# A change to a kernel

A Trainium2 kernel in raw Bass. Each change is traced through the code before it is run; then its result is given, and at the end why.

## The inputs

From the reference program:

~~~python
D_MODEL = 1024
BATCH = 1
SEQ = 512
DEPTH = 1
PLE_DIM = 256
D_FF = 2816
EPS = 1e-6
MLA_HEADS = 8
MLA_Q_RANK = 256
MLA_KV_RANK = 256
MLA_NOPE = 64
MLA_ROPE = 32
MLA_V = 64
ROPE_THETA = 10000.0
Q_BLOCK = 128
ML_HEADS = 4
ML_QK = 64
ML_V = 128
ML_CHUNK = 128
CONV_W = 5
N_DIR = 2
MLA_OUT = MLA_HEADS * MLA_V
ML_OUT = ML_HEADS * ML_V
IN_SPLITS = (MLA_Q_RANK, MLA_KV_RANK, MLA_ROPE, ML_HEADS * ML_QK, ML_HEADS * ML_QK, ML_OUT,
             N_DIR * ML_HEADS, N_DIR * ML_HEADS, ML_OUT, 2 * D_MODEL)
IN_WIDTH = sum(IN_SPLITS)
kernel_name = 'hybrid_mla_mlstm_macaron_encoder'
~~~

The reference program's inputs, by name, type and shape:

~~~text
x: float32 [1, 512, 1024]
p: float32 [1, 1, 512, 256]
positions: int32 [1, 512]
ffn1_pre_norm: float32 [1, 1024]
ffn1_post_norm: float32 [1, 1024]
ffn1_w_gate: float32 [1, 1024, 2816]
ffn1_w_up: float32 [1, 1024, 2816]
ffn1_w_down: float32 [1, 2816, 1024]
mix_pre_norm: float32 [1, 1024]
mix_post_norm: float32 [1, 1024]
w_in: float32 [1, 1024, 4144]
mla_q_norm: float32 [1, 256]
mla_kv_norm: float32 [1, 256]
mla_w_uq: float32 [1, 256, 768]
mla_w_uk: float32 [1, 256, 512]
mla_w_uv: float32 [1, 256, 512]
ml_conv_w: float32 [1, 5, 512]
ml_conv_b: float32 [1, 512]
ml_i_bias: float32 [1, 2, 4]
ml_f_bias: float32 [1, 2, 4]
ml_head_norm: float32 [1, 512]
w_branch_mla: float32 [1, 512, 1024]
w_branch_ml: float32 [1, 512, 1024]
w_out: float32 [1, 1024, 1024]
ffn2_pre_norm: float32 [1, 1024]
ffn2_post_norm: float32 [1, 1024]
ffn2_w_gate: float32 [1, 1024, 2816]
ffn2_w_up: float32 [1, 1024, 2816]
ffn2_w_down: float32 [1, 2816, 1024]
ple_pre_norm: float32 [1, 1024]
ple_post_norm: float32 [1, 1024]
ple_w_proj: float32 [1, 256, 1024]
ple_w_gate: float32 [1, 1024, 1024]
~~~

## The kernel

This version passes the check below. Parts that the changes do not touch are left out, as marked.

~~~python
from contextlib import ExitStack
import numpy as np
import concourse.bass as bass
from concourse import mybir
ALU = mybir.AluOpType
ACT = mybir.ActivationFunctionType
AX = mybir.AxisListType
F32 = mybir.dt.float32
F32R = mybir.dt.float32r
I32 = mybir.dt.int32
P = 128
S = 512
D = 1024
KD = D // P
TB = S // P
F = 2816
KF = F // P
PLE = 256
EPS = 1e-6
# ... lines 20 to 25 left out
RING = 4
CH = 1024
# ... lines 28 to 30 left out
C_MV = C_MK + MLH * MLQK
C_I = C_MV + MLH * MLV
C_F = C_I + 2 * MLH
# ... lines 34 to 40 stand in the diff
MQK = SPC + 1
UQ = MQK + 4
UK = UQ + 2
# ... lines 44 to 51 left out
EPA = WO + 8
UP2 = EPA + 1
DN2 = UP2 + UPN
# ... lines 55 to 66 left out
YBANK = [4, 5, 6, 7, 0, 1, 2, 3]
# ... lines 68 to 71 left out
E_CHUNK, E_BANKS = {2: EPA, 3: EPB}, [5, 6, 7, 3]
E_SPLIT = {2: (0, 3, 14, 24), 3: (0, 0, 12, 24)}
def loaded_totals():
# ... lines 75 to 80 stand in the diff
LOADED = loaded_totals()
def program(nc, w, const, out):
    ctx = ExitStack()
    with ctx:
        block_build(nc, w, const, out, ctx)
def block_build(nc, w, const, out, ctx):
# ... lines 87 to 99 left out
    v_hi = sb("v_hi", [P, KD, S], F32R)
    v_lo = sb("v_lo", [P, KD, S], F32R)
    w_raw = sb("w_raw", [P, RING, CH])
    w_hi = sb("w_hi", [P, RING, CH], F32R)
    w_lo = sb("w_lo", [P, RING, CH], F32R)
    r_b = sb("r_b", [P, S])
    sqacc = sb("sqacc", [P, S])
    scratch = sb("scratch", [P, 4, S])
    A0 = cursor[0]
    KB = 1024
    assert A0 % 2048 == 0
    ident = at("ident", [P, P], F32, A0 + 97 * KB)
# ... lines 112 to 119 stand in the diff
    vec_rows = ar("vec_rows", [P, P], 20)
    pos_i = ar("pos_i", [P, S], 94, I32)
# ... lines 122 to 159 left out
    B = [ctx.enter_context(nc.psum_tensor(f"bank{i}", [P, S], F32)) for i in range(8)]
    used = [0]
    def scol(n):
        a = used[0]
        used[0] += n
        assert used[0] <= 288
        return small[:, a:a + n]
    nw = [scol(16) for _ in range(4)]
    r1c = scol(4)
# ... lines 169 to 172 left out
    nb = scol(4)
    sums = scol(32)
    rsum = scol(4)
    halfpost = scol(16)
    decb = scol(16)
    den = scol(8)
    hsq = scol(16)
    hrs = scol(16)
    ifb = scol(2)
    sel = scol(2)
# ... lines 183 to 188 stand in the diff
    w_hi_done, w_lo_done, w_used = sem("w_hi_done"), sem("w_lo_done"), sem("w_used")
    consts_in, p_in = sem("consts_in"), sem("p_in")
    CONSTS = 16 * (len(VEC_ROWS) + 1)
    pool_step, dve_step, act_step = sem("pool_step"), sem("dve_step"), sem("act_step")
    pool_made, vecs_T, cols_ready = sem("pool_made"), sem("vecs_T"), sem("cols_ready")
    gains_in = sem("gains_in")
    X_PARTS = [(0, 2), (2, 4), (4, 6), (6, 8)]
    x_in = [sem(f"x_in{i}") for i in range(len(X_PARTS))]
    w0_second, w_hi_half, w_lo_half = sem("w0_second"), sem("w_hi_half"), sem("w_lo_half")
    ang_ready, cs_ready = sem("ang_ready"), sem("cs_ready")
    out_stored = sem("out_stored")
    m_out, Mb_in = sem("m_out"), [sem(f"Mb_in{d}") for d in range(2)]
    e_dram = nc.dram_tensor("e_rows", (P, 4, S), F32, kind="Internal").ap()
    m_dram = nc.dram_tensor("m_rows", (2, MLH, S), F32, kind="Internal").ap()
    class Signals(dict):
        def __init__(self, prefix):
            super().__init__()
            self.prefix = prefix
        def __missing__(self, name):
            self[name] = sem(f"{self.prefix}_{name}")
            return self[name]
    class Boundary:
        signals = Signals("boundary")
        PER = {"y_ready": (8, 7, 1, 7, 0), "y_copied": (0, 8, 8, 8, 0), "ysq_act": (0, 8, 8, 8, 8),
# ... lines 213 to 216 left out
        def __init__(self, n):
            self.n = n
        def __getitem__(self, name):
            return self.signals[name]
        def wait(self, eng, name, value):
            eng.wait_ge(self.signals[name], sum(self.PER[name][:self.n]) + value)
    bs = [Boundary(n) for n in range(5)]
    def three(o, ws, a_hi, a_lo, start, stop):
        whi, wlo = ws
        nc.tensor.matmul(o, whi, a_hi, start=start, stop=False)
        nc.tensor.matmul(o, whi, a_lo, start=False, stop=False)
        return nc.tensor.matmul(o, wlo, a_hi, start=False, stop=stop)
    def three_tm(o, ws, a_hi, a_lo, start, stop):
        whi, wlo = ws
        nc.tensor.matmul(o, a_hi, whi, start=start, stop=False)
        nc.tensor.matmul(o, a_hi, wlo, start=False, stop=False)
        return nc.tensor.matmul(o, a_lo, whi, start=False, stop=stop)
# ... lines 234 to 252 stand in the diff
        c = slice(512 * a, 512 * a + 512)
        sp.dma_start(w_raw[:, 0, c].rearrange("p (k c) -> p k c", k=2),
                     w["ffn1_w_gate"][0, 256 * a:256 * a + 256, 0:256].rearrange("(k p) c -> p k c", p=P)
                     ).then_inc(w_loaded[0] if a == 0 else w0_second, 16)
    def half_hi(act, n, a):
        c = slice(512 * a, 512 * a + 512)
        act.wait_ge(w_loaded[n], 16)
        if n == 0 and a == 1:
            act.wait_ge(w0_second, 16)
        nc.scalar.activation(w_hi[:, n, c], w_raw[:, n, c], ACT.Copy).then_inc(w_hi_half if a == 0 else w_hi_done, 1)
        hi_next[0] = n + a
    def half_lo(dve, n, a):
        c = slice(512 * a, 512 * a + 512)
        dve.wait_ge(w_hi_half if a == 0 else w_hi_done, n + 1)
        nc.vector.tensor_tensor(w_lo[:, n, c], w_raw[:, n, c], w_hi[:, n, c].bitcast(F32),
                                ALU.subtract).then_inc(w_lo_half if a == 0 else w_lo_done, 1)
        lo_next[0] = n + a
    hi_next, lo_next = [0], [0]
    def hi_upto(act, n):
        while hi_next[0] <= min(n, CHUNKS - 1):
            split_hi(act, hi_next[0])
            hi_next[0] += 1
    def lo_upto(dve, n):
        while lo_next[0] <= min(n, CHUNKS - 1):
            split_lo(dve, lo_next[0])
            lo_next[0] += 1
    def act_after(act, n):
        hi_upto(act, n + 3)
        act.wait_ge(w_used, n + 1)
    def dve_after(dve, n):
        lo_upto(dve, n + 3)
        dve.wait_ge(w_used, n + 1)
    dn, an, pn = [0], [0], [0]
    def dlink(dve, ins):
        dn[0] += 1
        ins.then_inc(dve_step, 1)
        dve.wait_ge(dve_step, dn[0])
# ... lines 290 to 292 left out
        act.wait_ge(act_step, an[0])
    def plink(pool, ins):
# ... lines 295 to 303 stand in the diff
        for k in range(3):
            dlink(dve, nc.vector.scalar_tensor_tensor(t, y, -0.5, y, ALU.mult, ALU.mult))
            dlink(dve, nc.vector.tensor_tensor(u, t, x, ALU.mult))
            last = nc.vector.scalar_tensor_tensor(dst if k == 2 else y, u, 1.5, y, ALU.add, ALU.mult)
            if k < 2:
                dlink(dve, last)
        return last
    def root_act(act, n):
        bs[n].wait(act, "r1_ready", 1)
# ... lines 313 to 321 stand in the diff
        dlink(dve, nc.vector.tensor_tensor(u, t, x, ALU.mult))
        return nc.vector.scalar_tensor_tensor(dst, u, 1.5, y, ALU.add, ALU.mult)
    def col(name, m):
        c = VEC[name] + m
        return cols[:, c:c + 1]
    def bcast_rows(o, c):
        for tb in range(TB):
            last = nc.tensor.matmul(o[:, tb * P:(tb + 1) * P], c[:, tb:tb + 1].broadcast_to([P, P]), ident[:],
# ... lines 330 to 336 left out
    def y_squares_pool(pool, n, p):
        b = bs[n]
        b.wait(pool, "ysq_act", p + 1)
        if p == 0:
            nc.gpsimd.tensor_copy(sqacc[:], scratch[:, 0, :]).then_inc(b["y_acc"], 1)
# ... lines 342 to 344 left out
    def y_sum(pe, n, p, first=False, last=False):
        b = bs[n]
        if p < ADDED[n]:
            b.wait(pe, "y_acc", ADDED[n])
            src = sqacc[:]
        else:
            b.wait(pe, "ysq_act", p + 1)
            src = scratch[:, p % 4, :]
# ... lines 353 to 360 left out
    def boundary_pe(pe, n):
# ... lines 362 to 366 left out
        y_sum(pe, n, 7, last=True)
# ... lines 368 to 372 left out
        b.wait(pe, "r1_ready", 2 if n == 1 else 1)
        b.wait(pe, "y_copied", KD)
        bcast_rows(B[R1_BANK], r1c).then_inc(b["r1b_ready"], 1)
# ... lines 376 to 379 left out
    def y_copy_dve(dve, n, p, ready):
        ready(dve, p)
        bs[n].wait(dve, "ysq_act", p + 1)
        nc.vector.tensor_copy(ys[:, p, :], ybank(p)).then_inc(bs[n]["y_copied"], 1)
    def y_square_act(act, n, p, ready):
        b = bs[n]
# ... lines 386 to 388 left out
        nc.scalar.activation(scratch[:, p % 4, :], ybank(p), ACT.Square).then_inc(b["ysq_act"], 1)
    def post_norm_dve(dve, n):
# ... lines 391 to 399 stand in the diff
    def h_tile_psum_dve(dve, n, m, post):
        b = bs[n]
# ... lines 402 to 406 left out
        nc.vector.scalar_tensor_tensor(h_bank(m), ys[:, m, :], post(m), B[R1_BANK][:], ALU.mult,
                                       ALU.mult).then_inc(b["t_ready"], 1)
        b.wait(dve, "t_ready", m + 1)
        nc.vector.tensor_tensor(h_bank(m), h_bank(m), h[:, m, :], ALU.add).then_inc(b["h_ready"], 1)
    def v_lo_psum_dve(dve, n, m, pre):
        b = bs[n]
        b.wait(dve, "h_kept", m + 1)
        nc.vector.scalar_tensor_tensor(v_lo[:, m, :], h_bank(m), pre(m), v_hi[:, m, :].bitcast(F32),
                                       ALU.mult, ALU.subtract).then_inc(b["v_ready"], 1)
    def boundary_dve(dve, n, post, pre, N):
# ... lines 417 to 419 left out
        bs[n].wait(dve, "r1b_ready", 1)
# ... lines 421 to 429 left out
    def v_tiles_psum_act(act, n, pre, N=None):
        b = bs[n]
        for m in range(KD):
            if n >= 2 and m == 2:
                hi_upto(act, N + 3)
            b.wait(act, "h_ready", m + 1)
            nc.scalar.activation(v_hi[:, m, :], h_bank(m), ACT.Copy, scale=pre(m)).then_inc(b["vhi_ready"], 1)
            nc.scalar.activation(h[:, m, :], h_bank(m), ACT.Copy).then_inc(b["h_kept"], 1)
            if n >= 2 and m == 0:
                e_act(act, n, 3)
            if m >= 4:
# ... lines 441 to 447 stand in the diff
            if m == 0:
                nc.gpsimd.tensor_copy(sqacc[:], scratch[:, 0, :]).then_inc(b["h_acc"], 1)
# ... lines 450 to 455 stand in the diff
            for j in js:
                if n == 0 and j < 2 and k == 0:
                    pe.wait_ge(w_lo_half, j + 1)
                elif k % 4 == (2 if n == 0 and j < 2 else 0):
                    pe.wait_ge(w_lo_done, N + j + 1)
            b.wait(pe, "vhi_ready", k + 1)
            for j in js:
                for f in range(2):
                    c = (k % 4) * 256 + f * P
                    o, (whi, wlo) = B[4 + 2 * (j % 2) + f], wv(N + j, c, c + P)
# ... lines 466 to 468 left out
            for j in js:
# ... lines 470 to 473 left out
                if k % 4 == 3:
                    last.then_inc(w_used, 1)
# ... lines 476 to 499 left out
        b.wait(pe, "h_acc", KD)
# ... lines 501 to 507 left out
    def lead_dve(dve, n, N):
        b = bs[n]
# ... lines 510 to 532 stand in the diff
            for j in range(loaded, 4):
                if N + j >= RING:
                    sp.wait_ge(w_lo_done, N + j - RING + 1)
# ... lines 536 to 593 stand in the diff
                        if k == tail[0]:
# ... lines 595 to 682 stand in the diff
        return lambda m: col(name, m)
    def ybank(p):
        return B[YBANK[p]][:]
    ms = Signals("mix")
    w_in = w["w_in"]
    def sp_chunk(sp, n, pieces):
        if n >= RING:
            sp.wait_ge(w_lo_done, n - RING + 1)
        for dst, src in pieces:
            sp.dma_start(dst, src).then_inc(w_loaded[n % RING], 16)
# ... lines 693 to 700 left out
    def mixer_sp(sp):
# ... lines 702 to 737 left out
        for j in range(8):
            g, half = (j % 2, j // 2) if j < 4 else (j // 2, j % 2)
# ... lines 740 to 748 left out
    def e_stored_act(act):
# ... lines 750 to 756 left out
        for kk in range(4):
# ... lines 758 to 781 left out
    def mixer_pe(pe):
# ... lines 783 to 868 left out
        for s in range(STEPS + 4):
            if s < STEPS:
                scores(s)
            if s >= 4:
# ... lines 873 to 875 left out
                c, kk = (s - 4) // 4, s % 4
# ... lines 877 to 942 left out
        for u in range(8):
# ... lines 944 to 952 left out
            first, final = u < 2, u >= 6
# ... lines 954 to 1000 left out
        for j in range(8):
            g, half = (j % 2, j // 2) if j < 4 else (j // 2, j % 2)
# ... lines 1003 to 1022 left out
    def conv_tap(dve, i):
# ... lines 1024 to 1026 left out
        src = conv_in[:, ct, j:j + S]
# ... lines 1028 to 1038 left out
    def mixer_dve(dve):
# ... lines 1040 to 1064 left out
        t0, t1 = scratch[:, 0, :], scratch[:, 1, :]
# ... lines 1066 to 1278 left out
    def mixer_act(act):
# ... lines 1280 to 1349 left out
        for d in range(2):
            act.wait_ge(ms["RQ_T"], d + 1)
            src = B[2 + d][:].rearrange("p (c q r) -> p c q r", c=4, q=4)
# ... lines 1353 to 1358 left out
        for d in range(2):
            for par in range(2):
                r = slice(64 * par, 64 * par + 64)
                src = B[3][r, 32 * d:32 * d + 32].rearrange("p (c r) -> p c r", c=4)[:, :, 4 * d + par:4 * d + par + 3:2]
# ... lines 1363 to 1464 left out
    def e_products_pe(pe, n, stretch):
# ... lines 1466 to 1469 left out
        for i in range(E_SPLIT[n][stretch], E_SPLIT[n][stretch + 1]):
            q, k, part = i // 6, i // 3 % 2, i % 3
            c = k * 512 + q * P
            whi, wlo = wv(chunk, c, c + P)
# ... lines 1474 to 1640 left out
    def vec_src(name):
        src = w[name][0]
        return src.rearrange("j (m p) -> (j m) p", p=P) if name == "ml_conv_w" else src.rearrange("(m p) -> m p", p=P)
    @block.sync
    def _(sp):
# ... lines 1646 to 1666 left out
        for j in range(8):
            half, g = (j // 2, j % 2) if j < 4 else (j % 2, j // 2)
            if j == 4:
                sp.wait_ge(p_in, 80)
                sp.wait_ge(w_used, DN2 + KF)
                sp.dma_start(e_sb[:, 0:4, :], e_dram).then_inc(p_in, 16)
            cols4(sp, PG + j, w["ple_w_gate"], half, 256 * g)
        for a in range(2):
            for tb in range(TB):
                sp.wait_ge(ps["o_out"], 4 * a + tb + 1)
                c = slice(512 * a, 512 * a + 512)
# ... lines 1678 to 1680 left out
    def _(pool):
        nc.gpsimd.memset(sqacc[:, 0:P], 1.0).then_inc(pool_made, 1)
        nc.gpsimd.memset(ones[:], 1.0).then_inc(pool_made, 1)
# ... lines 1684 to 1690 stand in the diff
        bs[1].wait(pool, "y_sum", 1)
        plink(pool, nc.gpsimd.memset(maskbig[:], 0.0))
        for d in range(2):
            sgn = 1 if d == 0 else -1
            nc.gpsimd.affine_select(out=maskbig[:, d, :], in_=maskbig[:, d, :], compare_op=ALU.is_ge, fill=BIG, base=0,
                                    pattern=[[sgn, P]], channel_multiplier=-sgn).then_inc(pool_made, 1)
# ... lines 1697 to 1703 stand in the diff
        gate_pool(pool)
    @block.vector
    def _(dve):
        b = bs[0]
        def x_tile(m):
            b.wait(dve, "vhi_ready", m + 1)
            nc.vector.scalar_tensor_tensor(v_lo[:, m, :], B[XBANK[m]][:], col("ffn1_pre_norm", m),
                                           v_hi[:, m, :].bitcast(F32), ALU.mult, ALU.subtract).then_inc(b["v_ready"], 1)
# ... lines 1712 to 1750 left out
        f1[2](dve, rope_angles, nope_ones)
        for p in range(KD):
            y_copy_dve(dve, 1, p, f1[4])
        boundary_dve(dve, 1, half_post(0), gain("mix_pre_norm"), CQ)
        mixer_dve(dve)
        for p in range(KD):
            if p == 4:
# ... lines 1758 to 1764 stand in the diff
        gate_dve(dve)
    @block.scalar
    def _(act):
        act.dma_start(vec_rows[0:8, :], vec_src("ffn1_pre_norm")).then_inc(gains_in, 16)
        act.wait_ge(pool_made, 2)
        nc.scalar.activation(sums[:, 0:1], ones[:, 0:1], ACT.Square)
        b = bs[0]
        def x_hi(m):
            b.wait(act, "y_ready", m + 1)
            nc.scalar.activation(v_hi[:, m, :], B[XBANK[m]][:], ACT.Copy, scale=col("ffn1_pre_norm", m)).then_inc(b["vhi_ready"], 1)
        def x_square(m):
            b.wait(act, "h_ready", m + 1)
            if m >= 4:
                b.wait(act, "h_acc", m - 3)
            nc.scalar.activation(scratch[:, m % 4, :], h[:, m, :], ACT.Square).then_inc(b["hsq_ready"], 1)
# ... lines 1780 to 1881 left out
~~~

## The check

Each version is built for the chip and then run in the instruction-level simulator with its race detector on. The run must end, and the outputs must be finite and agree with the reference within bounds. A version can fail by a data race, a semaphore race, a deadlock, NaN or inf, wrong values, a read of memory that it has not written, or a refusal by the build. The simulator fills memory that was never written with NaN and refuses most reads of bytes that still belong to an earlier tile. The race detector takes semaphore waits and drains, with what follows from them, as order. Queue order serves between TensorE's matmuls and transposes, except in the row-tile case below; on another engine it does not order a compute instruction's write after an earlier compute instruction's read, whatever the distance. It also counts as data races, when nothing orders them, two engines on one PSUM bank and 32-partition quadrant, reads included; two matmuls from different row tiles of one tiling mode into one bank and quadrant; and two Pool instructions in which different Q7 cores both read or both write the same 16 partitions, the cores being counted from each operand's start partition. A wait on an engine's compute instruction covers its earlier compute instructions. Most reads of SBUF or PSUM bytes last written under another tensor's name are refused, padding included.

## Change 1, to the kernel above

~~~diff
--- before.py
+++ after.py
@@ -34,7 +34,9 @@
 C_MO = C_F + 2 * MLH
 C_G = C_MO + MLH * MLV
 UP1 = 0
-UPN = 4 * (F // 256)
+LEADS = 2
+NI = F // 256
+UPN = 4 * LEADS
 DN1 = UP1 + UPN
 CQ = DN1 + KF
 SPC = CQ + 4
@@ -75,6 +77,8 @@
     dmas = {SPC: 5, UQ: 6, UQ + 1: 6}
     slot, out = [0] * RING, []
     for n in range(CHUNKS):
+        if n in (DN1, DN2):
+            slot = [a + 16 * (NI - LEADS) for a in slot]
         slot[n % RING] += 16 * dmas.get(n, 1)
         out.append(slot[n % RING])
     return out
@@ -112,8 +116,12 @@
     assert A0 + 97 * KB + 512 <= nc.sbuf_usable_end, (A0, nc.sbuf_usable_end)
     def ar(name, shape, kb, dt=F32):
         return at(name, shape, dt, A0 + int(kb * KB))
-    prod_hi = ar("prod_hi", [P, KF, S], 0, F32R)
-    prod_lo = ar("prod_lo", [P, KF, S], 44, F32R)
+    prod = ar("prod", [P, KF, S], 0)
+    vraw = ar("vraw", [P, KD, S], 28)
+    T_hi = ar("T_hi", [P, 4, 4, 256], 44, F32R)
+    T_lo = ar("T_lo", [P, 4, 4, 256], 60, F32R)
+    wsum = ar("wsum", [P, 4, 4, P], 76)
+    T1_raw = ar("T1_raw", [P, 4, 256], 84)
     ys = ar("ys", [P, KD, S], 0)
     tbuf = ar("tbuf", [P, 2, S], 90)
     x_tm = ar("x_tm", [P, TB, D], 0)
@@ -183,6 +191,7 @@
     mc = [scol(4), scol(4)]
     dcy = [scol(4), scol(4)]
     D8 = [scol(32), scol(32)]
+    epsr = scol(4)
     def sem(name):
         return ctx.enter_context(nc.semaphore(name))
     w_loaded = [sem(f"w_loaded{s}") for s in range(RING)]
@@ -234,19 +243,22 @@
     def wv(n, a, b):
         s = n % RING
         return w_hi[:, s, a:b], w_lo[:, s, a:b]
-    def split_hi(act, n, it=0):
+    hi_free = {}
+    def split_hi(act, n):
         if n >= CHUNKS:
             return
         s = n % RING
-        act.wait_ge(w_loaded[s], LOADED[n] + 16 * it)
-        if n >= RING or not isinstance(it, int):
-            act.wait_ge(w_used, n - RING + 1 + 4 * it)
+        act.wait_ge(w_loaded[s], LOADED[n])
+        if n in hi_free:
+            act.wait_ge(*hi_free[n])
+        elif n >= RING:
+            act.wait_ge(w_used, n - RING + 1)
         nc.scalar.activation(w_hi[:, s, :], w_raw[:, s, :], ACT.Copy).then_inc(w_hi_done, 1)
-    def split_lo(dve, n, it=0):
+    def split_lo(dve, n):
         if n >= CHUNKS:
             return
         s = n % RING
-        dve.wait_ge(w_hi_done, n + 1 + 4 * it)
+        dve.wait_ge(w_hi_done, n + 1)
         nc.vector.tensor_tensor(w_lo[:, s, :], w_raw[:, s, :], w_hi[:, s, :].bitcast(F32),
                                 ALU.subtract).then_inc(w_lo_done, 1)
     def first_chunk_half_sp(sp, a):
@@ -295,9 +307,13 @@
         pn[0] += 1
         ins.then_inc(pool_step, 1)
         pool.wait_ge(pool_step, pn[0])
-    def rsqrt(dve, dst, src, n, inv):
+    def mean_eps(x, src, inv, eps):
+        if eps is None:
+            return nc.vector.tensor_scalar(x, src, inv, EPS, ALU.mult, ALU.add)
+        return nc.vector.scalar_tensor_tensor(x, src, inv, eps, ALU.mult, ALU.add)
+    def rsqrt(dve, dst, src, n, inv, eps=None):
         x, y, t, u = (a[:, 0:n] for a in nw)
-        dlink(dve, nc.vector.tensor_scalar(x, src, inv, EPS, ALU.mult, ALU.add))
+        dlink(dve, mean_eps(x, src, inv, eps))
         dlink(dve, nc.vector.tensor_scalar(t.bitcast(I32), x.bitcast(I32), 1, None, ALU.logical_shift_right))
         dlink(dve, nc.vector.tensor_scalar(y.bitcast(I32), t.bitcast(I32), -1.0, float(0x5F3759DF),
                                            ALU.mult, ALU.add))
@@ -313,9 +329,9 @@
         nc.scalar.activation(nw[3][:, 0:TB], nw[0][:, 0:TB], ACT.Sqrt).then_inc(bs[n]["r1_root"], 1)
     def root_table_act():
         nc.scalar.activation(sums[:, 0:1], ones[:, 0:1], ACT.Sqrt)
-    def rsqrt_by_act(dve, n, dst, src, inv):
+    def rsqrt_by_act(dve, n, dst, src, inv, eps=None):
         x, y, t, u = (a[:, 0:TB] for a in nw)
-        nc.vector.tensor_scalar(x, src, inv, EPS, ALU.mult, ALU.add).then_inc(bs[n]["r1_ready"], 1)
+        mean_eps(x, src, inv, eps).then_inc(bs[n]["r1_ready"], 1)
         bs[n].wait(dve, "r1_root", 1)
         dlink(dve, nc.vector.reciprocal(y, u))
         dlink(dve, nc.vector.scalar_tensor_tensor(t, y, -0.5, y, ALU.mult, ALU.mult))
@@ -391,9 +407,9 @@
         b = bs[n]
         b.wait(dve, "y_sum", 1)
         if n == 1:
-            root = rsqrt_by_act(dve, n, r1c, B[YBANK[0]][:, 0:TB], 1.0 / D)
+            root = rsqrt_by_act(dve, n, r1c, B[YBANK[0]][:, 0:TB], 1.0 / D, epsr)
         else:
-            root = rsqrt(dve, r1c, B[YBANK[0]][:, 0:TB], TB, 1.0 / D)
+            root = rsqrt(dve, r1c, B[YBANK[0]][:, 0:TB], TB, 1.0 / D, epsr if n == 3 else None)
         root.then_inc(b["r1_ready"], 1)
     def h_bank(m):
         return B[H_BANKS[m % 3]][:]
@@ -441,7 +457,7 @@
                 b.wait(act, "h_acc", m - 3)
             b.wait(act, "h_kept", m + 1)
             nc.scalar.activation(scratch[:, m % 4, :], h[:, m, :], ACT.Square).then_inc(b["hsq_ready"], 1)
-    def h_squares_pool(pool, n):
+    def h_squares_pool(pool, n, beside=None):
         b = bs[n]
         for m in range(KD):
             b.wait(pool, "hsq_ready", m + 1)
@@ -450,6 +466,11 @@
             else:
                 b.wait(pool, "h_acc", m)
                 nc.gpsimd.tensor_tensor(sqacc[:], sqacc[:], scratch[:, m % 4, :], ALU.add).then_inc(b["h_acc"], 1)
+            if beside is not None and m < 5:
+                beside(m)
+        if beside is not None:
+            for m in range(5, KD):
+                beside(m)
     def lead_pe(pe, n, N, x_tiles=None):
         b = bs[n]
         def chunks(k, js):
@@ -510,23 +531,56 @@
         lo_upto(dve, N + 4)
         b.wait(dve, "h2_ready", 1)
         rsqrt(dve, rc, B[HSTAT_BANK][:, 0:TB], TB, 1.0 / D).then_inc(b["r2_ready"], 1)
+        if n in (0, 2):
+            dlink(dve, nc.vector.tensor_scalar(epsr, nw[0][:, 0:TB], EPS, None, ALU.mult))
         lo_upto(dve, N + 5)
         b.wait(dve, "r2b_ready", 1)
         nc.vector.tensor_copy(r_b[:], B[R2_BANK][:]).then_inc(b["rb_ready"], 1)
         b.wait(dve, "rb_ready", 1)
     def lead_act(act, n, N):
         hi_upto(act, N + 5)
-    def ffn(n, N, DN, wg, wu, wd):
-        gate0, silu0 = sem(f"f{n}_gate0"), sem(f"f{n}_silu0")
-        gate_scaled, silu_done = sem(f"f{n}_gate_scaled"), sem(f"f{n}_silu_done")
-        silu_r, prod_done = sem(f"f{n}_silu_r"), sem(f"f{n}_prod_done")
-        phi, prod_ready = sem(f"f{n}_phi"), sem(f"f{n}_prod_ready")
-        NI = F // 256
+    class Block:
+        signals = Signals("ffn")
+        PAIRS = NI - LEADS
+        PER = {"mm": 14 * PAIRS, "post": 8 * PAIRS, "rcopy": 6 * PAIRS, "s_sum": 8 * PAIRS, "s_hi": 8 * PAIRS,
+               "s_lo": 8 * PAIRS, "lead_out": 4 * LEADS, "gate_scaled": NI, "silu_done": NI, "prod_ready": NI, "phi": KF,
+               "plo": KF, "vraw_ready": KD, "t_raw": 4, "t_hi": 4, "t_lo": 4}
+        def __init__(self, n):
+            self.n = n
+        def __getitem__(self, name):
+            return self.signals[name]
+        def before(self, name):
+            return self.n * self.PER[name]
+        def wait(self, eng, name, value):
+            eng.wait_ge(self.signals[name], value + self.before(name))
+    def ffn(n, N, DN, wg, wu, wd, pre):
+        own = Block(n // 2)
         yb = bs[n + 1]
+        QUADS = 2 * (NI - LEADS)
+        T1, T2, T4, T3 = range(4)
+        FREED = (1, 5, 6, 7)
+        POST0 = 8
+        for g in range(4):
+            hi_free[DN + g] = (own["mm"], own.before("mm") + 7 * (QUADS - 1) + FREED[g])
+        def halves(ap):
+            return ap.rearrange("p (k c) -> p k c", k=4)
+        def raw_blocks(q):
+            a, b = (halves(w_raw[:, (N + 2 * q + e) % RING, :]) for e in range(2))
+            return a[:, :, 0:P], b[:, :, 0:P], a[:, :, P:2 * P], b[:, :, P:2 * P]
+        def raw_loaded(qd, e):
+            j = 2 * (qd % 2) + e
+            return w_loaded[(N + j) % RING], LOADED[N + 4 * (LEADS - 1) + j] + 16 * (qd // 2 + 1)
+        def lead_tiles(p):
+            return prod[:, 4 * p + 4:4 * p + 8, :]
+        def pair_tiles(p):
+            return lead_tiles(p) if p < LEADS else scratch[:, :, :]
+        def split_slot(tile, k):
+            s = k % 4
+            return tile[:, s // 2, 2 * (s % 2):2 * (s % 2) + 2, :].rearrange("p a c -> p (a c)")
         def sp_load(sp, i, j):
             m = N + j
-            up, half = (j // 2, j % 2) if not isinstance(i, int) else (j % 2, j // 2)
-            src = (wu if up else wg)[0, half * 512:half * 512 + 512, bass.ds(i * 256, 256)]
+            up, half = (j // 2, j % 2) if i > 0 else (j % 2, j // 2)
+            src = (wu if up else wg)[0, half * 512:half * 512 + 512, i * 256:i * 256 + 256]
             sp.dma_start(w_raw[:, m % RING, :].rearrange("p (k c) -> p k c", k=4),
                          src.rearrange("(k p) c -> p k c", p=P)).then_inc(w_loaded[m % RING], 16)
         def sp_prog(sp, loaded=0, after_lead=None):
@@ -536,58 +590,97 @@
                 sp_load(sp, 0, j)
             if after_lead is not None:
                 after_lead(sp)
-            with sp.Fori(1, NI) as i:
+            for i in range(1, NI):
                 for j in range(4):
-                    sp.wait_ge(w_lo_done, 4 * i + (N + j - RING + 1))
+                    if i <= LEADS:
+                        sp.wait_ge(w_lo_done, N + 4 * (i - 1) + j + 1)
+                    else:
+                        qd = 2 * (i - LEADS - 1) + j // 2
+                        own.wait(sp, "s_sum", 4 * qd + 4)
+                        own.wait(sp, "s_lo", 4 * qd + 2)
                     sp_load(sp, i, j)
-            def down(k, j):
-                m = DN + j
-                sp.wait_ge(w_lo_done, k + (DN - RING + 1))
-                sp.dma_start(w_raw[:, m % RING, :], wd[0, bass.ds(k * P, P), :]).then_inc(w_loaded[m % RING], 16)
-            with sp.Fori(0, KF // 4) as i:
-                for j in range(4):
-                    down(4 * i + j, j)
-            for j in range(KF // 4 * 4, KF):
-                down(j, j)
+            for k in range(KF):
+                m = DN + k
+                if k < RING:
+                    qd = QUADS - 2 + k // 2
+                    own.wait(sp, "s_sum", 4 * qd + 4)
+                    own.wait(sp, "s_lo", 4 * qd + 2)
+                else:
+                    sp.wait_ge(w_lo_done, m - RING + 1)
+                sp.dma_start(w_raw[:, m % RING, :], wd[0, k * P:k * P + P, :]).then_inc(w_loaded[m % RING], 16)
+        def block_pe(pe, i, q):
+            b = 4 - 4 * q
+            def product(g, off, step, a_hi, a_lo, bank, half, start):
+                s = (N + g) % RING
+                for kk in range(4):
+                    c = off + step * kk
+                    whi, wlo = w_hi[:, s, c:c + P], w_lo[:, s, c:c + P]
+                    o = B[b + bank][:, 256 * half:256 * half + 256]
+                    nc.tensor.matmul(o, whi, a_hi(kk), start=(start and kk == 0), stop=False, skip_group_check=True)
+                    nc.tensor.matmul(o, whi, a_lo(kk), start=False, stop=False, skip_group_check=True)
+                    last = nc.tensor.matmul(o, wlo, a_hi(kk), start=False, stop=(kk == 3), skip_group_check=True)
+                last.then_inc(own["mm"], 1)
+            def weights(g):
+                own.wait(pe, "s_lo", 8 * i + (4 * q + g + 1 - 8 * LEADS))
+            def v(half, t):
+                return [lambda kk, v_=v_: v_[:, 4 * half + kk, 256 * t:256 * t + 256] for v_ in (v_hi, v_lo)]
+            def T(x):
+                return [lambda kk, t_=t_: t_[:, x, kk, :] for t_ in (T_hi, T_lo)]
+            own.wait(pe, "post", 8 * i + (4 * q - 4 + POST0 - 8 * LEADS))
+            own.wait(pe, "lead_out", 4 + 4 * q)
+            weights(0)
+            product(0, 0, P, *v(0, 0), 0, 0, True)
+            weights(1)
+            product(1, 0, 2 * P, *v(1, 0), 1, 0, True)
+            weights(2)
+            own.wait(pe, "t_lo", T1 + 1)
+            product(2, 0, P, *T(T1), 2, 1, True)
+            weights(3)
+            own.wait(pe, "t_lo", T2 + 1)
+            own.wait(pe, "rcopy", 6 * i + (3 * q + 1 - 6 * LEADS))
+            product(3, 0, P, *T(T2), 0, 0, False)
+            own.wait(pe, "t_lo", T4 + 1)
+            product(1, P, 2 * P, *T(T4), 2, 0, False)
+            own.wait(pe, "t_lo", T3 + 1)
+            own.wait(pe, "rcopy", 6 * i + (3 * q + 2 - 6 * LEADS))
+            product(2, 4 * P, P, *T(T3), 0, 0, False)
+            product(3, 4 * P, P, *v(1, 1), 3, 0, True)
         def pe_prog(pe, x_tiles=None):
             lead_pe(pe, n, N, x_tiles)
-            with pe.Fori(1, NI) as i:
-                for j in range(4):
-                    pe.wait_ge(w_lo_done, 4 * i + (N + j + 1))
-                    if j == 0:
-                        pe.wait_ge(gate_scaled, 2 * i)
-                    if j == 2:
-                        pe.wait_ge(prod_done, 2 * i)
-                    for kk in range(4):
-                        k = 4 * (j % 2) + kk
-                        for f in range(2):
-                            c = kk * 256 + f * P
-                            last = three(B[2 * (j // 2) + f][:], wv(N + j, c, c + P), v_hi[:, k, :], v_lo[:, k, :],
-                                         k == 0, k == KD - 1)
-                    last.then_inc(w_used, 1)
+            for j in range(4):
+                pe.wait_ge(w_lo_done, N + 4 + j + 1)
+                if j == 2:
+                    bs[n].wait(pe, "rb_ready", 1)
+                for kk in range(4):
+                    k = 4 * (j % 2) + kk
+                    for f in range(2):
+                        c = kk * 256 + f * P
+                        last = three(B[2 * (j // 2) + f][:], wv(N + j, c, c + P), v_hi[:, k, :], v_lo[:, k, :],
+                                     k == 0, k == KD - 1)
+                last.then_inc(w_used, 1)
+            with pe.Fori(LEADS, NI) as i:
+                for q in range(2):
+                    block_pe(pe, i, q)
             def down(k, j, first=False):
                 pe.wait_ge(w_lo_done, k + (DN + 1))
-                ph = prod_hi[:, k, :] if isinstance(k, int) else prod_hi[:, bass.ds(k, 1), :].rearrange("p a s -> p (a s)")
-                pl = prod_lo[:, k, :] if isinstance(k, int) else prod_lo[:, bass.ds(k, 1), :].rearrange("p a s -> p (a s)")
+                own.wait(pe, "plo", k + 1)
                 for m in range(KD):
-                    if first and m == 4:
-                        pe.wait_ge(gate_scaled, 2 * NI)
-                    if first and m == 6:
-                        pe.wait_ge(prod_done, 2 * NI)
-                    last = three(B[YBANK[m]][:], wv(DN + j, m * P, (m + 1) * P), ph, pl, first, False)
+                    if first and m in (0, 4):
+                        own.wait(pe, "post", POST0 + 4 * (QUADS - 1 + m // 4))
+                    last = three(B[YBANK[m]][:], wv(DN + j, m * P, (m + 1) * P), split_slot(T_hi, j), split_slot(T_lo, j),
+                                 first, False)
                 last.then_inc(w_used, 1)
-            pe.wait_ge(prod_ready, 2 * (NI - 1))
             for k in range(4):
                 down(k, k, first=(k == 0))
             with pe.Fori(1, KF // 4) as i:
                 for j in range(4):
                     down(4 * i + j, j)
-            pe.wait_ge(prod_ready, 2 * NI)
             tail = range(KF // 4 * 4, KF)
             pe.wait_ge(w_lo_done, DN + KF)
+            own.wait(pe, "plo", KF)
             for m in range(KD):
                 for k in tail:
-                    last = three(B[YBANK[m]][:], wv(DN + k, m * P, (m + 1) * P), prod_hi[:, k, :], prod_lo[:, k, :],
+                    last = three(B[YBANK[m]][:], wv(DN + k, m * P, (m + 1) * P), split_slot(T_hi, k), split_slot(T_lo, k),
                                  False, k == KF - 1)
                     if m == KD - 1:
                         last.then_inc(w_used, 1)
@@ -595,88 +688,234 @@
                             y_sum(pe, n + 1, 6, first=True)
                 if m < KD - 1:
                     last.then_inc(yb["y_ready"], 1)
-        def gates_dve(dve, i, first):
-            for f in range(2):
-                dve.wait_ge(w_used, 4 * i + (N + (3 if first else 2)))
-                if not first:
-                    dve.wait_ge(prod_ready, 2 * i + f - 1)
-                nc.vector.tensor_tensor(scratch[:, f, :], B[(4 if first else 0) + f][:], r_b[:],
-                                        ALU.mult).then_inc(gate0 if first else gate_scaled, 1)
-            for f in range(2):
-                dve.wait_ge(silu0 if first else silu_done, (f + 1) if first else 2 * i + (f - 1))
-                nc.vector.tensor_tensor(scratch[:, f, :], scratch[:, f, :], r_b[:], ALU.mult).then_inc(silu_r, 1)
-        def ups_dve(dve, i, first):
-            dve.wait_ge(w_used, 4 * i + (N + 4))
-            for f in range(2):
-                dve.wait_ge(silu_r, 2 * i + (f + 1))
-                if not first:
-                    dve.wait_ge(phi, 2 * i + (f - 1))
-                nc.vector.tensor_tensor(scratch[:, 2 + f, :], B[(6 if first else 2) + f][:], scratch[:, f, :],
-                                        ALU.mult).then_inc(prod_done, 1)
-            for f in range(2):
-                dve.wait_ge(phi, 2 * i + (f + 1))
-                o = prod_lo[:, 2 * i + f, :] if first else prod_lo[:, bass.ds(2 * i + f, 1), :].rearrange("p a s -> p (a s)")
-                hh = prod_hi[:, 2 * i + f, :] if first else prod_hi[:, bass.ds(2 * i + f, 1), :].rearrange("p a s -> p (a s)")
-                nc.vector.tensor_tensor(o, scratch[:, 2 + f, :], hh.bitcast(F32), ALU.subtract).then_inc(prod_ready, 1)
-        def dve_prog(dve, between=None, late=None):
-            dve.sem_inc(gate_scaled, 2)
+        def gate_scale_dve(dve, p):
+            if p < LEADS:
+                own.wait(dve, "lead_out", 4 * p + 2)
+            else:
+                own.wait(dve, "post", POST0 + 4 * (2 * (p - LEADS) + 1))
+            G = pair_tiles(p)[:, 0:2, :]
+            nc.vector.tensor_tensor(G, G, r_b[:, None, :].broadcast_to([P, 2, S]), ALU.mult).then_inc(own["gate_scaled"], 1)
+        def prod_dve(dve, p):
+            if p < LEADS:
+                own.wait(dve, "lead_out", 4 * p + 4)
+            else:
+                own.wait(dve, "post", POST0 + 4 * (2 * (p - LEADS) + 2))
+            own.wait(dve, "silu_done", p + 1)
+            X = pair_tiles(p)
+            nc.vector.tensor_tensor(prod[:, 2 * p:2 * p + 2, :], X[:, 0:2, :], X[:, 2:4, :], ALU.mult).then_inc(own["prod_ready"], 1)
+        def silu_act(act, p):
+            own.wait(act, "gate_scaled", p + 1)
+            G = pair_tiles(p)[:, 0:2, :]
+            nc.scalar.activation(G, G, ACT.Silu).then_inc(own["silu_done"], 1)
+        def group_ap(g, q):
+            if g == 1:
+                return w_raw[:, (N + 2 * q + 1) % RING, :], slice(0, CH)
+            if g == 0:
+                return raw_blocks(q)[0], slice(0, CH // 2)
+            return wsum[:, 2 * g - 4:2 * g - 2, :, :].rearrange("p a k c -> p (a k c)"), slice(0, CH)
+        def group_hi(act, qd, g):
+            if qd == QUADS:
+                hi_upto(act, DN + g)
+                return
+            if g < 2:
+                act.wait_ge(*raw_loaded(qd, g))
+            else:
+                own.wait(act, "s_sum", 4 * qd + 2 * g - 2)
+            if qd == 0:
+                act.wait_ge(w_used, N + 4 * (LEADS - 1) + g + 1)
+            else:
+                own.wait(act, "mm", 7 * (qd - 1) + FREED[g])
+            src, c = group_ap(g, qd % 2)
+            o = w_hi[:, (N + g) % RING, c]
+            nc.scalar.activation(halves(o) if g == 0 else o, src, ACT.Copy).then_inc(own["s_hi"], 1)
+        def group_lo(dve, qd, g):
+            if qd == QUADS:
+                lo_upto(dve, DN + g)
+                return
+            own.wait(dve, "s_hi", 4 * qd + g + 1)
+            src, c = group_ap(g, qd % 2)
+            o, hh = w_lo[:, (N + g) % RING, c], w_hi[:, (N + g) % RING, c].bitcast(F32)
+            if g == 0:
+                o, hh = halves(o), halves(hh)
+            nc.vector.tensor_tensor(o, src, hh, ALU.subtract).then_inc(own["s_lo"], 1)
+        def T_source(x):
+            return (T1_raw[:], vraw[:, 0:4, 0:256], vraw[:, 4:8, 0:256], vraw[:, 0:4, 256:512])[x]
+        def T_hi_act(act, x):
+            own.wait(act, "t_raw", x + 1)
+            nc.scalar.activation(T_hi[:, x, :, :], T_source(x), ACT.Copy).then_inc(own["t_hi"], 1)
+        def T_lo_dve(dve, x):
+            own.wait(dve, "t_hi", x + 1)
+            nc.vector.tensor_tensor(T_lo[:, x, :, :], T_source(x), T_hi[:, x, :, :].bitcast(F32),
+                                    ALU.subtract).then_inc(own["t_lo"], 1)
+        def T_raw_dve(dve, x):
+            a, b = {T1: (vraw[:, 0:4, 256:512], vraw[:, 0:4, 0:256]), T2: (vraw[:, 4:8, 256:512], T1_raw[:]),
+                    T4: (vraw[:, 4:8, 0:256], vraw[:, 0:4, 0:256]), T3: (vraw[:, 4:8, 256:512], vraw[:, 0:4, 256:512])}[x]
+            if x == T1:
+                own.wait(dve, "vraw_ready", KD)
+            if x in (T2, T4):
+                own.wait(dve, "t_raw", x)
+            nc.vector.tensor_tensor(T_source(x), a, b, ALU.subtract).then_inc(own["t_raw"], 1)
+        def phi_act(act, k):
+            own.wait(act, "prod_ready", k // 2 + 1)
+            if k < 4:
+                own.wait(act, "mm", 7 * (QUADS - 1) + 3 + k // 2)
+            else:
+                act.wait_ge(w_used, DN + k - 3)
+            nc.scalar.activation(split_slot(T_hi, k), prod[:, k, :], ACT.Copy).then_inc(own["phi"], 1)
+        def plo_dve(dve, k):
+            own.wait(dve, "phi", k + 1)
+            nc.vector.tensor_tensor(split_slot(T_lo, k), prod[:, k, :], split_slot(T_hi, k).bitcast(F32),
+                                    ALU.subtract).then_inc(own["plo"], 1)
+        def posts_dve(dve, qd, stage):
+            q = qd % 2
+            b = 4 - 4 * q
+            X = scratch[:, 2 * q:2 * q + 2, :]
+            t0, t1 = slice(0, 256), slice(256, 512)
+            if stage == 0:
+                own.wait(dve, "rcopy", 3 * qd + 1)
+                own.wait(dve, "mm", 7 * qd + 2)
+                nc.vector.tensor_tensor(X[:, 0, t0], X[:, 0, t0], B[b + 1][:, t0], ALU.add).then_inc(own["post"], 1)
+            elif stage == 1:
+                own.wait(dve, "rcopy", 3 * qd + 2)
+                own.wait(dve, "mm", 7 * qd + 5)
+                nc.vector.tensor_tensor(X[:, 0, t1], X[:, 0, t1], B[b + 2][:, t1], ALU.add).then_inc(own["post"], 1)
+            elif stage == 2:
+                own.wait(dve, "rcopy", 3 * qd + 3)
+                own.wait(dve, "mm", 7 * qd + 6)
+                nc.vector.tensor_tensor(X[:, 1, :], X[:, 1, :], B[b + 2][:], ALU.add).then_inc(own["post"], 1)
+            else:
+                own.wait(dve, "mm", 7 * qd + 7)
+                own.wait(dve, "post", POST0 + 4 * qd + 2)
+                nc.vector.tensor_tensor(X[:, 0, t1], X[:, 0, t1], B[b + 3][:, t0], ALU.add).then_inc(own["post"], 1)
+        def dve_prog(dve, between=None, late=None, arena_free=None):
+            if n == 0:
+                dve.sem_inc(own["post"], POST0)
             lead_dve(dve, n, N)
-            gates_dve(dve, 0, True)
+            gate_scale_dve(dve, 0)
+            T_raw_dve(dve, T1)
             lo_upto(dve, N + 6)
-            ups_dve(dve, 0, True)
-            assert lo_next[0] == N + 7
-            with dve.Fori(1, NI) as i:
-                for j in range(3):
-                    split_lo(dve, N + 3 + j, i)
-                gates_dve(dve, i, False)
-                split_lo(dve, N + 6, i)
-                ups_dve(dve, i, False)
+            T_raw_dve(dve, T2)
+            prod_dve(dve, 0)
+            T_raw_dve(dve, T4)
+            T_raw_dve(dve, T3)
+            lo_upto(dve, N + 7)
+            for x in range(4):
+                T_lo_dve(dve, x)
+            group_lo(dve, 0, 0)
+            group_lo(dve, 0, 1)
+            gate_scale_dve(dve, 1)
+            group_lo(dve, 0, 2)
+            group_lo(dve, 0, 3)
+            prod_dve(dve, 1)
+            if arena_free is not None:
+                arena_free(dve)
+            for qd in range(QUADS):
+                posts_dve(dve, qd, 0)
+                group_lo(dve, qd + 1, 0)
+                posts_dve(dve, qd, 1)
+                group_lo(dve, qd + 1, 1)
+                posts_dve(dve, qd, 2)
+                group_lo(dve, qd + 1, 2)
+                if qd == QUADS - 1:
+                    plo_dve(dve, 0)
+                posts_dve(dve, qd, 3)
+                group_lo(dve, qd + 1, 3)
+                if qd % 2 == 0:
+                    gate_scale_dve(dve, LEADS + qd // 2)
+                else:
+                    prod_dve(dve, LEADS + qd // 2)
+            for k in range(1, 4):
+                plo_dve(dve, k)
             if between is not None:
                 between()
-            with dve.Fori(0, KF // 4) as i:
-                for j in range(4):
-                    split_lo(dve, DN + 3 + j, i)
+            for k in range(4, KF):
+                lo_upto(dve, DN + k)
+                plo_dve(dve, k)
             if late is not None:
                 late()
-            lo_next[0] = DN + 3 + KF // 4 * 4
             lo_upto(dve, DN + KF + 1)
-        def silu_act(act, i, first):
+        def lead_out_act(act, p, up):
             for f in range(2):
-                act.wait_ge(gate0 if first else gate_scaled, (f + 1) if first else 2 * i + (f + 1))
-                nc.scalar.activation(scratch[:, f, :], scratch[:, f, :], ACT.Silu).then_inc(silu0 if first else silu_done, 1)
-        def phi_act(act, i, first):
-            for f in range(2):
-                act.wait_ge(prod_done, 2 * i + (f + 1))
-                o = prod_hi[:, 2 * i + f, :] if first else prod_hi[:, bass.ds(2 * i + f, 1), :].rearrange("p a s -> p (a s)")
-                nc.scalar.activation(o, scratch[:, 2 + f, :], ACT.Copy).then_inc(phi, 1)
+                act.wait_ge(w_used, N + 4 * p + (4 if up else 3 if p == 0 else 2))
+                nc.scalar.activation(lead_tiles(p)[:, 2 * up + f, :], B[4 - 4 * p + 2 * up + f][:], ACT.Copy).then_inc(own["lead_out"], 1)
+        def r_copy_act(act, qd, e):
+            if qd >= 2 and e == 0:
+                own.wait(act, "prod_ready", LEADS + qd // 2)
+            own.wait(act, "mm", 7 * qd + (1, 4, 6)[e])
+            A = B[4 - 4 * (qd % 2)][:, 0:256]
+            X = scratch[:, 2 * (qd % 2):2 * (qd % 2) + 2, :]
+            if e < 2:
+                nc.scalar.activation(X[:, 0, 256 * e:256 * e + 256], A, ACT.Copy).then_inc(own["rcopy"], 1)
+            else:
+                nc.scalar.activation(X[:, 1, :].rearrange("p (t c) -> p t c", t=2), A[:, None, :].broadcast_to([P, 2, 256]),
+                                     ACT.Copy).then_inc(own["rcopy"], 1)
         def act_prog(act, late=None, arena_free=None):
             lead_act(act, n, N)
-            silu_act(act, 0, True)
+            lead_out_act(act, 0, 0)
             hi_upto(act, N + 6)
-            phi_act(act, 0, True)
+            lead_out_act(act, 0, 1)
+            silu_act(act, 0)
+            T_hi_act(act, T1)
+            hi_upto(act, N + 7)
+            for x in (T2, T4, T3):
+                T_hi_act(act, x)
             if arena_free is not None:
                 arena_free(act)
-            with act.Fori(1, NI) as i:
-                for j in range(3):
-                    split_hi(act, N + 3 + j, i)
-                silu_act(act, i, False)
-                split_hi(act, N + 6, i)
-                phi_act(act, i, False)
-            with act.Fori(0, KF // 4) as i:
-                for j in range(4):
-                    split_hi(act, DN + 3 + j, i)
+            bs[n].wait(act, "h_acc", KD)
+            group_hi(act, 0, 0)
+            group_hi(act, 0, 1)
+            lead_out_act(act, 1, 0)
+            group_hi(act, 0, 2)
+            silu_act(act, 1)
+            group_hi(act, 0, 3)
+            lead_out_act(act, 1, 1)
+            for qd in range(QUADS):
+                r_copy_act(act, qd, 0)
+                group_hi(act, qd + 1, 0)
+                if qd % 2 == 1:
+                    silu_act(act, LEADS + qd // 2)
+                r_copy_act(act, qd, 1)
+                group_hi(act, qd + 1, 1)
+                r_copy_act(act, qd, 2)
+                group_hi(act, qd + 1, 2)
+                if qd == QUADS - 1:
+                    phi_act(act, 0)
+                group_hi(act, qd + 1, 3)
+            for k in range(1, 4):
+                phi_act(act, k)
+            for k in range(4, KF):
+                hi_upto(act, DN + k)
+                phi_act(act, k)
             if late is not None:
                 late()
-            hi_next[0] = DN + 3 + KF // 4 * 4
             hi_upto(act, DN + KF + 1)
+        def pool_prog(pool):
+            def keep_raw(m):
+                nc.gpsimd.tensor_scalar(vraw[:, m, :], h[:, m, :], pre(m), None, ALU.mult).then_inc(own["vraw_ready"], 1)
+            h_squares_pool(pool, n, keep_raw)
+            for qd in range(QUADS):
+                A11, A12, A21, A22 = raw_blocks(qd % 2)
+                S1, S3, S2, S4 = (wsum[:, a, :, :] for a in range(4))
+                for e in range(2):
+                    pool.wait_ge(*raw_loaded(qd, e))
+                if qd >= 1:
+                    own.wait(pool, "s_lo", 4 * (qd - 1) + 3)
+                nc.gpsimd.tensor_tensor(S1, A21, A22, ALU.add).then_inc(own["s_sum"], 1)
+                nc.gpsimd.tensor_tensor(S3, A11, A21, ALU.subtract).then_inc(own["s_sum"], 1)
+                if qd >= 1:
+                    own.wait(pool, "s_lo", 4 * (qd - 1) + 4)
+                own.wait(pool, "s_sum", 4 * qd + 1)
+                nc.gpsimd.tensor_tensor(S2, S1, A11, ALU.subtract).then_inc(own["s_sum"], 1)
+                own.wait(pool, "s_sum", 4 * qd + 3)
+                nc.gpsimd.tensor_tensor(S4, A12, S2, ALU.subtract).then_inc(own["s_sum"], 1)
         def y_wait(eng, p):
             if p < KD - 1:
                 yb.wait(eng, "y_ready", p + 1)
             else:
                 eng.wait_ge(w_used, DN + KF)
-        return sp_prog, pe_prog, dve_prog, act_prog, y_wait, sp_load
-    f1 = ffn(0, UP1, DN1, w["ffn1_w_gate"], w["ffn1_w_up"], w["ffn1_w_down"])
-    f2 = ffn(2, UP2, DN2, w["ffn2_w_gate"], w["ffn2_w_up"], w["ffn2_w_down"])
+        return sp_prog, pe_prog, dve_prog, act_prog, y_wait, sp_load, pool_prog
+    f1 = ffn(0, UP1, DN1, w["ffn1_w_gate"], w["ffn1_w_up"], w["ffn1_w_down"], lambda m: col("ffn1_pre_norm", m))
+    f2 = ffn(2, UP2, DN2, w["ffn2_w_gate"], w["ffn2_w_up"], w["ffn2_w_down"], lambda m: col("ffn2_pre_norm", m))
     def half_post(a):
         return lambda m: halfpost[:, 8 * a + m:8 * a + m + 1]
     def gain(name):
@@ -1684,7 +1923,7 @@
         plink(pool, nc.gpsimd.memset(ident[:], 0.0))
         nc.gpsimd.affine_select(out=ident[:], in_=ident[:], compare_op=ALU.not_equal, fill=1.0, base=0,
                                 pattern=[[-1, P]], channel_multiplier=1).then_inc(pool_made, 1)
-        h_squares_pool(pool, 0)
+        f1[6](pool)
         for p in range(ADDED[1]):
             y_squares_pool(pool, 1, p)
         h_squares_pool(pool, 1)
@@ -1697,7 +1936,7 @@
         mixer_pool(pool)
         for p in range(ADDED[2]):
             y_squares_pool(pool, 2, p)
-        h_squares_pool(pool, 2)
+        f2[6](pool)
         for p in range(ADDED[3]):
             y_squares_pool(pool, 3, p)
         h_squares_pool(pool, 3)
@@ -1758,7 +1997,7 @@
                 pT_dve(dve)
             y_copy_dve(dve, 2, p, y_wo(dve_after))
         boundary_dve(dve, 2, gain("mix_post_norm"), gain("ffn2_pre_norm"), UP2)
-        f2[2](dve)
+        f2[2](dve, None, None, e_stored_act)
         for p in range(KD):
             y_copy_dve(dve, 3, p, f2[4])
         boundary_dve(dve, 3, half_post(1), gain("ple_pre_norm"), PG)
~~~

### Trace

1. Hunks, in order.
- Constants: `LEADS = 2`, `NI = 11`, `UPN` 44 → 8, so `DN1 = 8`; later chunk numbers fall.
- `loaded_totals`: adds `16 * 9` per slot at `DN1`, `DN2`.
- Arena in KiB: `prod` 0–44, `vraw` 28–44, `T_hi` 44–60, `T_lo` 60–76, `wsum` 76–84, `T1_raw` 84–88.
- `epsr = scol(4)`; `mean_eps`, `rsqrt`, `rsqrt_by_act`, `post_norm_dve` take `epsr` for n = 1, 3.
- `split_hi`/`split_lo` lose `it`; `hi_free` added.
- `h_squares_pool` gains `beside`.
- `lead_dve` writes `epsr`.
- `Block` signals; `ffn` rewritten as seven block products per quad on banks `b..b+3`, `b = 4 - 4q`, with new SP, PE, DVE, ACT, Pool programs.
- Pool calls `f1[6]`, `f2[6]`; DVE passes `e_stored_act`.

2. Load counts, N = 0. Each slot receives one load per `i`. `LOADED[4+j]` covers i = 0, 1; `raw_loaded` adds `16 * (qd // 2 + 1)`: qd 0 gives i = 2, qd 17 gives +144, i = 10. `LOADED[DN1]` = previous + 144 + 16. These agree. For i ≥ 3 SP waits `s_sum 4qd+4` and `s_lo 4qd+2` for the quad that last read those slots; `s_lo` follows `s_hi`, so ACT's reads of `w_raw` are covered as well.

3. Algebra. S1 = A21+A22, S3 = A11−A21, S2 = S1−A11, S4 = A12−S2; T1 = B12−B11, T2 = B22−T1, T3 = B22−B12, T4 = B21−B11 (sign reversed). `wsum` order is S1, S3, S2, S4, so group 2 = [S1|S3], group 3 = [S2|S4]. Products: mm1 A11·B11 → bank0; mm2 A12·B21 → bank1; mm3 S1·T1 → bank2 half 1; mm4 S2·T2 added to bank0; mm5 A22·T4 → bank2 half 0; mm6 S3·T3 added to bank0; mm7 S4·B22 → bank3. Then C11 = P1+P2, C12 = (P1+P6)+P5+P3, C21 = U3 + A22(B21−B11), C22 = U3+P5. C21 should be U3 − A22·(T2−B21) with T2−B21 = B22−B12+B11−B21. Test with only B22 = 1, A22 = 1: T2 = 1, T3 = 1, S2 = 1, S3 = 0, so U3 = 1, and the printed T4 pair gives 0, where C21 must be 0 in total.

4. The step 3 reading took `vraw[:, 0:4, 0:256]` as B11. `T_source(T2)` is that same slice, and `T_raw_dve` runs T2 before T4 with `own.wait(dve, "t_raw", x)`, x = 2. So T4 = B21 − T2 = −1 in the test, U3 + A22·T4 = 0. The algebra holds. T3 is written in place over B12 after T1 has read it; the `t_raw ≥ 2` wait precedes it.

5. Written bits in bank 2. mm3 has `start=True` on half 1; the Trainium skill, "PSUM — Partial Sum Buffer", states that such a matmul clears the bits of the whole bank. mm5 with `start=False` on half 0 therefore overwrites, then accumulates. In bank 0, ACT's reads leave the bits set, so mm4 and mm6 add to P1.

6. PSUM engine pairs within a quad. ACT reads bank b after `mm` 1, 4, 6; mm4 waits `rcopy 3qd+1`, mm6 waits `rcopy 3qd+2` (6i+3q+1−12 = 3qd+1). DVE reads b+1 after mm2, b+2 after mm5 and mm6, b+3 after mm7; PE writes none of these later in the quad. Reuse at qd: `post ≥ 8+4(qd−1)`, all four posts of qd−2, and stage 2 waits `rcopy 3qd+3`. For f2, `before("post")` = 72 while f1 leaves 8+72 = 80, which `POST0` matches. qd 0 waits `lead_out 4`, qd 1 waits `lead_out 8`; later trips are covered by post. `down(first)` waits post 76 for banks 4–7 (qd 16) and 80 for banks 0–3 (qd 17). All closed.

7. Second lead block writes B0, B1 at j = 0 with only `w_lo_done ≥ N+5`, and B2, B3 after `rb_ready`. The removed `gate_scaled` wait was pre-met at i = 1 by `sem_inc(gate_scaled, 2)`; the removed `prod_done` wait followed `rb_ready` on DVE. `HSTAT_BANK`, `R2_BANK` and `H_BANKS` are left out.

8. Weight slots. `group_hi(qd, g)` waits `mm 7(qd−1)+FREED[g]`: slot 0 last read by mm1, slot 1 by mm5, slot 2 by mm6, slot 3 by mm7. `w_lo` follows through `s_hi`. `hi_free` gives 119+FREED for chunks DN..DN+3. `w_used` gets 4+4 then 22 increments, matching `UPN = 8`.

9. Split slots. Slots 0, 1 overlay `T[:, 0]` (T1, last read by mm3 of qd 17: wait 122); slots 2, 3 overlay `T[:, 1]` (T2, mm4: wait 123). For k ≥ 4, `w_used ≥ DN+k−3` is down(k−4) complete, since down(j) raises it to DN+j+1. For k = 20, 21 that is down(16), down(17), before the tail.

10. Scratch and arena. `r_copy_act(qd, 0)` waits `prod_ready 2+qd//2`: qd 2 needs 3, from `prod_dve(2)` after qd 1. `gate_scale_dve(p)` waits post 8+4(qd+1); `prod_dve` waits its posts and `silu_done`. qd 0 overwrites scratch after ACT's `h_acc KD` wait. `lead_tiles` occupy `prod[4:12]` (8–24 KiB); `prod_dve(2)` overwrites 4, 5 after later post waits cover the earlier DVE reads. `prod[14:]` overlays `vraw` from p = 7, after DVE's own waits pass `T_lo_dve`, which waited `t_hi`. Each read follows a write under its own name. The reads of x_tm and vec_rows before the first `lead_tiles` write at n = 0 are left out.

11. Pool. S2 waits `s_sum 4qd+1` (S1); S4 waits 4qd+3. Overwrites wait `s_lo` of groups 2 and 3 of the previous quad. All operands start at partition 0 in SBUF, so each core keeps its own 16 partitions. `keep_raw(m)` reads `h[:, m]` after `hsq_ready m+1`, and m ≥ 5 after 8; `x_square` waits `h_ready` and `v_tiles_psum_act` waits `h_kept`. It reads `cols`, which ACT read earlier for `vhi_ready`. `s_sum` has a single incrementing engine.

12. Deadlock check, qd 0→1. `group_hi(1,0)` needs load i = 2 slot 2, issued after `w_lo_done N+7`, and mm1. `group_hi(1,2)` needs `s_sum 6`, which needs `s_lo 3`, already done. Load i = 3, j = 0 needs `s_sum 4`, `s_lo 2`. At qd 17, `plo_dve(0)` needs `phi 1`, which needs `prod_ready 1` and mm 122, then `posts` stage 3 needs mm7, independent of plo. No cycle appears.

13. Scale. One factor `r_b` is dropped from gate·up. Originally silu(g·r)·r·u; now silu(g·r)·u, so y is scaled by 1/r. The norm needs eps/r² = eps·(mean+eps) = `nw[0]·EPS`, which is `epsr`. That read of `nw[0]` follows `dlink` waits inside `rsqrt`; the write is linked. `scalar_tensor_tensor` takes one PSUM tensor and one SBUF tensor, which is legal. The `scol` total cannot be formed from the printed lines.

14. Weighing. No printed line gives a certain fault. The riskiest new access is PE accumulating mm4 and mm6 into bank b between ACT's reads, closed by `own.wait(pe, "rcopy", ...)`. Next is `prod` overlaying `vraw`, closed by DVE's `t_hi` and post waits. The left-out bank names and arena readers leave room for a race, and extra rounding from the block scheme is modest in split fp32. The forecast is a pass.

Verdict before the run: it passes the check (chance of passing: 62 in 100).

### Result

The version passed the check.

## Why change 1 passed

A near version failed with a data race:

~~~text
PsumBankConflict: PSUM bank conflict (core 0): DVE READ(bank6) and the earlier PE WRITE(bank6) both use PSUM bank 6, partitions 0-31, and nothing orders them: the earlier instruction is PE instruction #306 and engine DVE is only synchronized with PE instructions through #294.
Prior Instruction I-6246 :  PE Matmult out=[dt.float32@bank6_set:[[512, 128], [1, 256]]] in=[dt.float32r@T_hi_64_set+2816:[[4096, 128], [1, 256]], dt.float32r@w_lo_57_set+1920:[[4096, 128], [1, 128]]] start_tensor_calc=False stop_tensor_calc=True tile_size=(128, 128) tile_position=(0, 0)  update:S[ffn_mm]++1
[cut]
~~~

From that version to this one:

~~~diff
--- before.py
+++ after.py
@@ -778,5 +778,5 @@
             elif stage == 1:
                 own.wait(dve, "rcopy", 3 * qd + 2)
-                own.wait(dve, "mm", 7 * qd + 3)
+                own.wait(dve, "mm", 7 * qd + 5)
                 nc.vector.tensor_tensor(X[:, 0, t1], X[:, 0, t1], B[b + 2][:, t1], ALU.add).then_inc(own["post"], 1)
             elif stage == 2:
~~~

The weakest place is bank `b + 2` in `block_pe`, which TensorE writes twice per quad. The third product, `product(2, 0, P, *T(T1), 2, 1, True)`, fills columns 256 to 511. The fifth, `product(1, P, 2 * P, *T(T4), 2, 0, False)`, fills columns 0 to 255. Stage 1 of `posts_dve` reads only `B[b + 2][:, t1]`, whose data is complete at `mm` = 7·qd + 3. Its `rcopy 3 * qd + 2` wait adds only the fourth product.

The deciding rule is in the message and in the Trainium skill, "PSUM — Partial Sum Buffer": two engines must be kept apart per bank and 32-partition quadrant, even on disjoint columns. `own.wait(dve, "mm", 7 * qd + 5)` holds the read until the fifth product completes.

The near version waited for `7 * qd + 3`. Its message names bank6, which is `b + 2` for q = 0. The prior matmul I-6246 writes 256 columns, has `stop_tensor_calc=True` and updates `ffn_mm`. Its operand `T_hi` +2816 is 2·1024 + 3·256 (T4, kk = 3), and `w_lo` +1920 is 1024 + 128 + 3·256 (slot 1). This is the last matmul of the fifth product. The skill page reports an error status and wrong reads for such collisions on trn2; neither version was run on a chip.

The trace in hindsight. Step 6 decided it: "b+2 after mm5 and mm6" is the closing wait, though it was not singled out; step 14 ranked the accumulation into bank b as riskiest instead.

Step 3 is false: "T4 = B21−B11" and "C21 = U3 + A22(B21−B11)" are wrong, and so is the mismatch drawn from them; its target U3 − A22·(T2−B21) is right. The operand holds T2 by then, so T4 = B21 − T2; step 4 corrected this.

Steps 7, 10 and 13 rested on left-out lines: bank constants, earlier arena readers and the `scol` total. The pass settles these, and the rounding doubt, for the simulator's check only.

To carry over. When several matmul products are packed into column halves of one PSUM bank, check that each VectorE or ScalarE read waits for the last TensorE write to that bank that could overlap it, not only for the product whose columns it reads.
